# A change to a kernel

A Trainium2 kernel in raw Bass. Each change is traced through the code before it is run; then its result is given, and at the end why.

## The inputs

From the reference program:

~~~python
D_MODEL = 1024
BATCH = 1
SEQ = 2048
DEPTH = 1
DEC_BATCH = 1
DEC_SEQ = 64
PAST_LEN = 128
CHUNK = 64
MIX_WIDTH = D_MODEL
ATTN_WIDTH = MIX_WIDTH // 2
POOL_WIDTH = MIX_WIDTH - ATTN_WIDTH
HEAD_DIM = 64
N_HEADS = ATTN_WIDTH // HEAD_DIM
POOL_WINDOWS = (2, 4, 8, 16)
N_POOL_GROUPS = len(POOL_WINDOWS)
POOL_GROUP = POOL_WIDTH // N_POOL_GROUPS
POOL_HIST = max(POOL_WINDOWS) - 1
Q_BLOCK = 128
EPS = 1e-6
IN_COLS = 4 * ATTN_WIDTH + N_HEADS + 2 * POOL_WIDTH
kernel_name = "fox_pool_hybrid_stream_step"
_drawn_inputs = setup_inputs
def setup_inputs(seed: int = 0) -> dict:
    key = jax.random.key(seed)
    ks = jax.random.split(key, 20)
    f32 = jnp.float32
    D = D_MODEL
    nrm = lambda k, s: jax.random.normal(k, s, f32)
    return {
        "x_prompt": nrm(ks[0], (BATCH, SEQ, D)),
        "x_sample": nrm(ks[1], (DEC_BATCH, DEC_SEQ, D)),
        "c_prompt": nrm(ks[2], (BATCH, D)),
        "c_sample": nrm(ks[3], (DEC_BATCH, D)),
        "cache_k": nrm(ks[4], (DEPTH, DEC_BATCH, PAST_LEN, N_HEADS, HEAD_DIM)),
        "cache_v": nrm(ks[5], (DEPTH, DEC_BATCH, PAST_LEN, N_HEADS, HEAD_DIM)),
        "cache_logf": jax.nn.log_sigmoid(nrm(ks[6], (DEPTH, DEC_BATCH, PAST_LEN, N_HEADS)) + 2.0),
        "state_pool": nrm(ks[7], (DEPTH, DEC_BATCH, POOL_HIST, POOL_WIDTH)),
        "norm_g": 1.0 + 0.05 * nrm(ks[8], (DEPTH, D)),
        "w_ada": 0.3 * D ** -0.5 * nrm(ks[9], (DEPTH, D, 3 * D)),
        "b_ada": 0.02 * nrm(ks[10], (DEPTH, 3 * D)),
        "w_in": D ** -0.5 * nrm(ks[11], (DEPTH, D, IN_COLS)),
        "b_f": 0.1 * nrm(ks[12], (DEPTH, N_HEADS)),
        "w_pool": POOL_GROUP ** -0.5 * nrm(ks[13], (DEPTH, N_POOL_GROUPS, POOL_GROUP, POOL_GROUP)),
        "pool_scale": 1.0 + 0.1 * nrm(ks[14], (DEPTH, POOL_WIDTH)),
        "w_out": MIX_WIDTH ** -0.5 * nrm(ks[15], (DEPTH, MIX_WIDTH, D)),
        "final_g": 1.0 + 0.05 * nrm(ks[16], (D,)),
    }
def setup_inputs(seed=0):
    import zlib
    import numpy as np
    out = dict(_drawn_inputs(seed))
    spreads = {}
    factors = {'cache_k': 8.0, 'cache_v': 8.0, 'cache_logf': 8.0, 'state_pool': 8.0, 'pool_scale': 7.873}
    for name, (base, spread) in spreads.items():
        noise = np.random.default_rng([zlib.crc32(name.encode()), seed]).standard_normal(out[name].shape)
        drawn = base * np.exp(spread * noise) if base else spread * noise
        out[name] = __import__('jax').numpy.asarray(drawn.astype(out[name].dtype))
    for name, factor in factors.items():
        out[name] = (out[name] * factor).astype(out[name].dtype)
    return out
~~~

## The kernel

This version passes the check below. Parts that the changes do not touch are left out, as marked.

~~~python
from contextlib import ExitStack
import concourse.bass as bass
from concourse import mybir
F32 = mybir.dt.float32
F32R = mybir.dt.float32r
BF16 = mybir.dt.bfloat16
ALU = mybir.AluOpType
ACT = mybir.ActivationFunctionType
AX = mybir.AxisListType.X
P = 128
D = 1024
KT = D // P
SEQ = 2048
DEC = 64
PAST = 128
HEADS = 8
DH = 64
PAIRS = HEADS // 2
GROUPS = 4
WINDOWS = (2, 4, 8, 16)
HIST = 15
A = 512
T = SEQ + DEC
TC = T + PAST
NQ = SEQ // P
EPS = 1e-6
SCALE = 1.0 / 8.0
MASKED = -1e30
CHUNKS = [(0, 512), (512, 512), (1024, 512), (1536, 288), (1824, 288)]
NCH = len(CHUNKS)
COL_Q, COL_K, COL_V, COL_AG, COL_F = 0, A, 2 * A, 3 * A, 4 * A
COL_U = COL_F + HEADS
COL_PG = COL_U + A
ROW_CP, ROW_CS, ROW_G, ROW_B, ROW_PS, NROWS = 0, 8, 16, 24, 48, 52
class Scope(ExitStack):
    def __init__(self, nc, tag):
        super().__init__()
        self.nc, self.tag = nc, tag
    def sb(self, name, shape, dt=F32):
        return self.enter_context(self.nc.sbuf_tensor(f"{self.tag}_{name}", shape, dt))
    def ps(self, name, shape, dt=F32):
        return self.enter_context(self.nc.psum_tensor(f"{self.tag}_{name}", shape, dt))
    def sem(self, name):
        return self.enter_context(self.nc.semaphore(f"{self.tag}_{name}"))
def raw(x):
    return x.bitcast(F32)
class Tile:
    def __init__(self, n, kind, g):
        self.n, self.kind, self.g = n, kind, g
        base = {"K": COL_K, "Q": COL_Q, "U": COL_U, "PG": COL_PG, "AG": COL_AG}[kind]
        self.col = base + g * P
        self.split = kind in ("K", "Q")
class Chunk:
    def __init__(self, i, tile, c):
        self.i, self.tile, self.c = i, tile, c
        self.c0, self.n = CHUNKS[c]
class Use:
    def __init__(self, j, slots):
        self.j, self.slot, self.turn = j, j % slots, j // slots
TILE_ORDER = ([("K", 0), ("Q", 0)] + [(kind, g) for g in range(GROUPS) for kind in ("U", "PG")]
              + [(kind, g) for g in range(1, PAIRS) for kind in ("Q", "K")] + [("AG", g) for g in range(PAIRS)])
TILES = [Tile(n, kind, g) for n, (kind, g) in enumerate(TILE_ORDER)]
TILE_CHUNKS = [Chunk(NCH * t.n + c, t, c) for t in TILES for c in range(NCH)]
NT = NQ + 1
PARTS = [(p * 512, 512) for p in range(4)] + [(SEQ, DEC)]
NP = len(PARTS)
U_DEC = HIST + SEQ
U_ALL = U_DEC + HIST + DEC
ACC_RING, M_RING, F_RING, ROW_RING, HL_RING, D_RING = 5, 3, 2, 2, 2, 2
# ... lines 70 to 96 left out
PROJECT_EVENTS = project_events()
def uses(kinds, slots):
    found = [(kind, x) for kind, x in PROJECT_EVENTS if kinds(kind, x)]
    return {(kind, x.i if isinstance(x, Chunk) else x): Use(j, slots) for j, (kind, x) in enumerate(found)}
def chunk_in(kinds):
    return lambda kind, x: kind == "chunk" and x.tile.kind in kinds
M_USES = uses(lambda kind, x: kind in ("cache", "state", "f_sum", "f_turn", "k_rows", "mix", "tails"), M_RING)
F_EV = {}
# ... lines 105 to 110 left out
F_USES = {key: Use(j, F_RING) for key, j in F_EV.items()}
HL_EV = {}
# ... lines 113 to 119 left out
HL_USES = {key: Use(j, HL_RING) for key, j in HL_EV.items()}
ROW_EV = {}
# ... lines 122 to 124 left out
ROW_USES = {key: Use(j, ROW_RING) for key, j in ROW_EV.items()}
SPLIT_CHUNKS = [ch.i for ch in TILE_CHUNKS if ch.tile.split]
PLAIN_CHUNKS = [ch.i for ch in TILE_CHUNKS if not ch.tile.split]
K_CHUNKS = [ch.i for ch in TILE_CHUNKS if ch.tile.kind == "K"]
def stage_project(nc, io, keep, dram):
    ODD = [1.0 / n for n in (15, 13, 11, 9, 7, 5, 3)]
    NM = NT * HEADS
    VC = A + HEADS
    HALF = A // 2
    V_HALF = ((0, HALF + HEADS), (HALF + HEADS, VC))
    GATE_AT = 3
    with Scope(nc, "prj") as s:
        with Scope(nc, "ini") as a:
            ah = a.sb("ah", [P, KT, T])
            al = a.sb("al", [P, KT, T])
# ... lines 140 to 143 left out
        one_b = s.sb("one_b", [P, KT])
# ... lines 145 to 151 left out
        one = s.sb("one", [P, P])
# ... lines 153 to 209 left out
         d_step, d_ok, z_hi, z_lo, fill) = (s.sem(f"t_{n}") for n in names)
        of_out = [s.sem(f"of_out{n}") for n in range(F_RING)]
        row_out = [s.sem(f"row_out{n}") for n in range(ROW_RING)]
        hl_out = [s.sem(f"hl_out{n}") for n in range(HL_RING)]
        cols, ident = keep["cols"], keep["ident"]
        rows = ah[0:NROWS, KT - 1, 528:528 + P]
        slab = al[:, :, 0:2 * D]
        graw = ah[:, :, D:2 * D]
        vraw = ah[:, :, 0:VC]
        mrow = al[0:2, 0, 0:2 * D]
        grow = ah[0:2, 0, D:2 * D]
        gate_b = al[0:2, 1, D:2 * D]
        pair = sc[:, :].rearrange("p (w k) -> p k w", w=2)
        win = io["w_in"][0].rearrange("(k p) n -> p k n", p=P)
        wada = io["w_ada"][0].rearrange("(k p) n -> p k n", p=P)
        GATE_SLOT = (GATE_AT + 2) % 2
        ITEMS = NT + 1
        block = s.enter_context(nc.Block())
        def rows_of(t):
            return DEC if t == NQ else P
        def token_rows(name, t):
            return io[f"{name}_prompt"][0, 0, t * P:(t + 1) * P] if t < NQ else io[f"{name}_sample"][0, 0]
        def turn_slot(t):
            return t % 2 if t < GATE_AT + 2 else (t + 1) % 2
        def v_slot(t):
            return (t + 1) % 2
        def v_uses(t):
            return (t + 1) // 2
        def split_slots(t, even):
            v = vs[:, v_slot(t), :, :].rearrange("p (a g e) c -> p a g e c", a=2, e=2)
            return (v[:, :, :, 0, 0:DH], v[:, :, :, 1, DH:P]) if even else (v[:, :, :, 0, DH:P], v[:, :, :, 1, 0:DH])
        def heads(x):
            v = x.rearrange("p a (g e d) -> p a g e d", e=2, d=DH)
            return v[:, :, :, 0, :], v[:, :, :, 1, :]
        def v_full_of(t):
            return vf[:, v_slot(t), :].rearrange("p (a c) -> p a c", a=2)
        def u_pieces(c0, n):
            prompt = min(n, max(0, SEQ - c0))
            pieces = [(HIST + c0, 0, prompt)] if prompt else []
            return pieces + ([(U_DEC + HIST + c0 + prompt - SEQ, prompt, n - prompt)] if prompt < n else [])
        def k_blocks(ch):
            end = min(ch.n, SEQ - ch.c0)
            blocks = [(o, min(P, end - o)) for o in range(0, end, P)]
            return blocks + ([(end, ch.n - end)] if end < ch.n else [])
        def k_groups(ch):
            blocks = k_blocks(ch)
            whole = sum(1 for o, n in blocks if n == P)
            return [(0, P, whole)] + [(b, n, 1) for b, (o, n) in enumerate(blocks) if n < P]
        def k_dst(ch, b, n, count):
            off, _ = k_blocks(ch)[b]
            tok, ch_cols = ch.c0 + off, slice(ch.tile.g * 2, ch.tile.g * 2 + 2)
            if tok >= SEQ:
                return io["k_sample"][0, 0, tok - SEQ:tok - SEQ + n, ch_cols, :].rearrange("(b q) h d -> q b (h d)", b=1)
            return io["k_prompt"][0, 0, tok:tok + n * count, ch_cols, :].rearrange("(b q) h d -> q b (h d)", b=count)
        def row_dmas(key):
            kind, x = key
            return {"k_rows": len(k_groups(TILE_CHUNKS[x])) if kind == "k_rows" else 0, "z": 0, "tails": 1}[kind]
        def row_free(key):
            use = ROW_USES[key]
            return 16 * sum(row_dmas(k) for k, v in ROW_USES.items() if v.slot == use.slot and v.j < use.j)
        def row_z(key):
            before = [k for k, v in ROW_USES.items() if v.j == ROW_USES[key].j - ROW_RING and k[0] == "z"]
            return before[0][1][0] * NP + before[0][1][1] + 1 if before else 0
        def of_ags(use):
            return 16 * sum(1 for k, v in F_USES.items() if v.slot == use.slot and v.j < use.j
                            and k not in ("cache", "state") and TILE_CHUNKS[k].tile.kind == "AG")
        def of_before(use):
            return next((k for k, v in F_USES.items() if v.j == use.j - F_RING), None)
        def m_wait(eng, sem, key, ahead):
            eng.wait_ge(sem, M_USES[key].j + ahead)
        def store_v(sp, t):
            n, b = rows_of(t), v_slot(t)
            sp.wait_ge(vf_ok, t + 1)
            sp.dma_start(token_rows("v", t).rearrange("s h d -> s (h d)"), vf[0:n, b, :]).then_inc(v_out[b], 16)
            sp.wait_ge(vlo_ok, t + 2)
            sp.dma_start(dram["v"][t, 0:n, :], raw(vs[0:n, b, :, :]).rearrange("p h c -> p (h c)")).then_inc(vs_out[b], 16)
        def load_weights(sp, n):
            if n >= 1:
                sp.wait_ge(wt_lo, n)
            else:
                sp.wait_ge(xn_ok, NT)
            sp.dma_start(wraw[:, :, :], win[:, :, TILES[n].col:TILES[n].col + P]).then_inc(wt_in, 16)
        def store_chunk(sp, ch):
            t, cs = ch.tile, slice(ch.c0, ch.c0 + ch.n)
            if t.split:
                use = HL_USES[ch.i]
                name = "k" if t.kind == "K" else "q"
                sp.wait_ge(free_d, SPLIT_CHUNKS.index(ch.i) + 1)
                sp.dma_start(dram[name][t.g, 0, :, cs], raw(ohi[use.slot][:, 0:ch.n])).then_inc(hl_out[use.slot], 16)
                sp.dma_start(dram[name][t.g, 1, :, cs], raw(olo[use.slot][:, 0:ch.n])).then_inc(hl_out[use.slot], 16)
            elif t.kind == "AG":
                use = F_USES[ch.i]
                sp.wait_ge(free_a, PLAIN_CHUNKS.index(ch.i) + 1)
                sp.dma_start(dram["ag"][t.g, :, cs], of[use.slot][:, 0:ch.n]).then_inc(of_out[use.slot], 16)
        @block.sync
        def _(sp):
            small = [("c_prompt", ROW_CP, KT), ("c_sample", ROW_CS, KT), ("norm_g", ROW_G, KT),
                     ("b_ada", ROW_B, 24), ("pool_scale", ROW_PS, GROUPS)]
            for name, r, n in small:
                sp.dma_start(rows[r:r + n, :], io[name].rearrange("a (k p) -> (a k) p", p=P)).then_inc(rows_in, 16)
            for k in range(KT):
                sp.dma_start(slab[:, k, :], wada[:, k, 0:2 * D]).then_inc(ada_in[k], 16)
            for n, k in enumerate((slice(0, 4), slice(4, 8))):
                sp.dma_start(vraw[:, k, 0:HALF], win[:, k, COL_V:COL_V + HALF]).then_inc(vw_in[n], 16)
                sp.dma_start(vraw[:, k, HALF:HALF + HEADS], win[:, k, COL_F:COL_F + HEADS]).then_inc(vw_in[n], 16)
                sp.dma_start(vraw[:, k, HALF + HEADS:VC], win[:, k, COL_V + HALF:COL_V + A]).then_inc(vw_in[n], 16)
            sp.dma_start(vf[:, v_slot(-1), :], io["cache_v"][0, 0].rearrange("s h d -> s (h d)")).then_inc(cv_in, 16)
            sp.dma_start(bfb[:, :], io["b_f"][0].partition_broadcast(P)).then_inc(small_in, 16)
            sp.dma_start(pastf[:, :], io["cache_logf"][0, 0]).then_inc(small_in, 16)
            for k in range(0, KT, 2):
                sp.dma_start(graw[:, k:k + 2, :], wada[:, k:k + 2, 2 * D:]).then_inc(g_in, 16)
            sp.wait_ge(m_full, 1)
            sp.dma_start(gate_b, io["b_ada"][:, 2 * D:].partition_broadcast(2)).then_inc(gb_in, 16)
            b = v_slot(-1)
            sp.wait_ge(vlo_ok, 1)
            sp.dma_start(dram["v"][NT, :, :], raw(vs[:, b, :, :]).rearrange("p h c -> p (h c)")).then_inc(vs_out[b], 16)
            for t in range(NT):
                if t == GATE_AT:
                    sp.wait_ge(g_ok, 2)
                    sp.dma_start(dram["gate"][:, :], grow).then_inc(g_out, 16)
                if t == NT - 2:
                    load_weights(sp, 0)
                store_v(sp, t)
            sp.wait_ge(v_full, NT)
            sp.dma_start(of[F_USES["cache"].slot][:, :], io["cache_k"][0, 0].rearrange("s h d -> s (h d)")).then_inc(ck_in, 16)
            sp.dma_start(of[F_USES["state"].slot][0:HIST, :], io["state_pool"][0, 0]).then_inc(sp_in, 16)
            for kind, x in PROJECT_EVENTS:
                if kind == "weights":
                    load_weights(sp, x)
# ... lines 339 to 341 left out
                elif kind == "state":
# ... lines 343 to 350 left out
                    sp.dma_start(sa[:, 0:GROUPS * P].rearrange("p (g c) -> p g c", g=GROUPS),
                                 io["w_pool"][0].rearrange("g c d -> c g d")).then_inc(wp_in, 16)
                elif kind == "f_turn":
                    sp.wait_ge(f_ok, 1)
                    sp.dma_start(io["logf_prompt"][0, 0].rearrange("(t p) h -> p t h", p=P), lf[:, 0:NQ, :]).then_inc(f_out, 16)
                    sp.dma_start(io["logf_sample"][0, 0], lf[0:DEC, NQ, :]).then_inc(f_out, 16)
                    sp.wait_ge(f_part, 5)
                    m_wait(sp, m_free, ("f_turn", 0), 1)
                    hi, (lo, nhi, nlo) = raw(fhi[:, :, :]), (fr[:, i, :, :] for i in range(3))
                    for r, (q, k) in enumerate(((hi, None), (None, nhi), (lo, None), (None, nlo))):
                        for name, x in (("fq", q), ("fk", k)):
                            src = one[:, :] if x is None else x[:, 0, :]
                            sp.dma_start(dram[f"{name}p"][r].rearrange("h (t p) -> (h t) p", p=P), src).then_inc(f_out, 16)
                            src = one[0:HEADS, 0:DEC] if x is None else x[0:HEADS, 1, 0:DEC]
                            sp.dma_start(dram[f"{name}d"][r, :, 0:DEC], src).then_inc(f_out, 16)
                        src = one[0:HEADS, :] if k is None else k[HEADS:2 * HEADS, 1, :]
                        sp.dma_start(dram["fkd"][r, :, DEC:DEC + PAST], src).then_inc(f_out, 16)
                elif kind == "k_rows":
                    use = ROW_USES["k_rows", x.i]
# ... lines 370 to 373 left out
                elif kind == "z":
                    use, (g, p) = HL_USES[x], x
                    p0, w = PARTS[p]
                    sp.wait_ge(z_lo, g * NP + p + 1)
                    for part, src in enumerate((ohi, olo)):
                        sp.dma_start(dram["z"][part, PAIRS + g, :, p0:p0 + w], raw(src[use.slot][:, 0:w])).then_inc(hl_out[use.slot], 16)
                elif kind == "tails":
                    use = ROW_USES["tails", x]
                    m_wait(sp, m_free, ("tails", x), 1)
                    dst = io["pool_prompt"][0, 0] if x == 0 else io["pool_sample"][0, 0]
                    sp.dma_start(dst, row[use.slot][0:HIST, :]).then_inc(row_out[use.slot], 16)
            store_chunk(sp, TILE_CHUNKS[-1])
            sp.wait_ge(g_out, 16)
            sp.wait_ge(f_out, 16 * 22)
            for n in range(2):
                sp.wait_ge(hl_out[n], 32 * sum(1 for v in HL_USES.values() if v.slot == n))
                sp.wait_ge(of_out[n], 16 * sum(1 for k, v in F_USES.items() if v.slot == n and k not in ("cache", "state")
                                               and TILE_CHUNKS[k].tile.kind == "AG"))
                sp.wait_ge(row_out[n], 16 * sum(row_dmas(k) for k, v in ROW_USES.items() if v.slot == n))
        @block.gpsimd
        def _(pool):
            pool.memset(ident[:, :], 0.0).then_inc(const, 1)
            pool.memset(keep["mask"][:, :], 0.0).then_inc(const, 1)
            pool.memset(one[:, :], 1.0).then_inc(const, 1)
            pool.wait_ge(const, 3)
# ... lines 399 to 404 left out
            pool.wait_ge(const, 6)
            pool.tensor_copy(keep["identb"][:, :], ident[:, :]).then_inc(const, 1)
            pool.memset(fx[:, :, :], 0.0).then_inc(fill, 1)
            for g, w in enumerate(WINDOWS):
# ... lines 409 to 418 left out
                                   ALU.subtract).then_inc(wt_lo, 1)
        @block.tensor
        def _(pe):
            def turn(t):
                n, b = rows_of(t), turn_slot(t)
                pe.wait_ge(xn_ok, t + 1)
                if t == GATE_AT + 2:
                    pe.wait_ge(hf_ok, KT * t)
                elif t == GATE_AT + 3:
                    pe.wait_ge(g_ok, 2)
                elif t >= 2:
                    pe.wait_ge(hf_ok, KT * (t - 1))
                for k in range(KT):
                    mm = pe.transpose(xps[b][:, k * P:k * P + n], xn[0:n, t % 2, k * P:(k + 1) * P], ident[0:n, 0:n])
                mm.then_inc(xturn, 1)
            def gate():
                pe.wait_ge(g_in, 64)
                pe.wait_ge(hf_ok, KT * (GATE_AT + 1))
                for n in range(2):
                    for k in range(KT):
                        mm = pe.matmul(xps[GATE_SLOT][0:2, n * 512:(n + 1) * 512], pair[:, k, :], graw[:, k, n * 512:(n + 1) * 512],
                                       start=(k == 0), stop=(k == KT - 1))
                mm.then_inc(g_full, 1)
            def value(t):
                n = rows_of(t)
                pe.wait_ge(lo_ok, t + 1)
                if t >= 2:
                    pe.wait_ge(vlo_ok, t)
                ts = slice(t * P, t * P + n)
                for k in range(KT):
                    if t == 0:
                        pe.wait_ge(w_lo, k + 1)
                    for h, w in ((hhi, vhi_w), (hhi, vlo_w), (hlo, vhi_w)):
                        for half, (a0, a1) in enumerate(V_HALF):
                            mm = pe.matmul(vps[t % 2][0:n, half, 0:a1 - a0], h[:, k, ts], w[:, k, a0:a1],
                                           start=(k == 0 and h is hhi and w is vhi_w), stop=(k == KT - 1 and h is hlo))
                mm.then_inc(v_full, 1)
            pe.wait_ge(rows_in, 80)
            pe.wait_ge(const, 4)
            pe.transpose(ada[0][:, 0:NROWS], rows[:, :], ident[0:NROWS, 0:NROWS]).then_inc(turned, 1)
            pe.wait_ge(silu_ok, 1)
            for k in range(KT):
                pe.wait_ge(ada_in[k], 16)
                for n in range(4):
                    mm = pe.matmul(ada[n][0:2, :], pair[:, k, :], slab[:, k, n * 512:(n + 1) * 512],
                                   start=(k == 0), stop=(k == KT - 1))
            mm.then_inc(m_full, 1)
            turn(0)
            pe.wait_ge(m_row, 4)
            for n in range(2 * KT):
                mm = pe.transpose(ada[0][:, 2 * n:2 * n + 2], mrow[:, n * P:(n + 1) * P], ident[0:2, 0:2])
            mm.then_inc(m_col, 1)
            turn(1)
            for t in range(NT):
                if t == GATE_AT:
                    gate()
                if t + 2 < NT:
                    turn(t + 2)
                value(t)
            for kind, x in PROJECT_EVENTS:
# ... lines 479 to 512 left out
                elif kind == "f_sum":
                    pe.wait_ge(f_ok, 2)
                    NF = NQ * HEADS
# ... lines 516 to 520 left out
                elif kind == "f_turn":
                    m_wait(pe, m_free, ("f_sum", 0), 1)
                    pe.transpose(bank[:, 0:P], fs[:, 0:P], ident[:, :])
                    pe.transpose(bank[0:2 * HEADS, P:2 * P], fs[:, P:P + 2 * HEADS], ident[:, :]).then_inc(m_done, 1)
                elif kind == "k_rows":
                    pe.wait_ge(kf_ok, K_CHUNKS.index(x.i) + 1)
# ... lines 527 to 544 left out
        def _(act):
            def load_x(t):
                if t >= NT:
                    return
                n = rows_of(t)
                if t >= 2:
                    act.wait_ge(xn_ok, t - 1)
                src = io["x_prompt"][0, t * P:(t + 1) * P, :] if t < NQ else io["x_sample"][0]
                act.dma_start(xt[0:n, t % 2, :], src).then_inc(x_in[t % 2], 16)
            def square(t):
                n = rows_of(t)
                act.wait_ge(x_in[t % 2], 16 * (t // 2 + 1))
                if t >= 1:
                    act.wait_ge(sq, t)
                act.activation(junk[0:n, :], xt[0:n, t % 2, :], ACT.Square, accum_out=st[0:n, 0, t:t + 1]).then_inc(sq, 1)
            def root(t):
                n = rows_of(t)
                act.wait_ge(var, 2 * t + 2)
                act.activation(st[0:n, 3, t:t + 1], st[0:n, 2, t:t + 1], ACT.Sqrt).then_inc(rs, 1)
            def norm(t):
                n = rows_of(t)
                if t >= 2:
                    act.wait_ge(xturn, t - 1)
                act.wait_ge(nr, 3 * t + 3)
                act.activation(xn[0:n, t % 2, :], xt[0:n, t % 2, :], ACT.Copy, scale=st[0:n, 5, t:t + 1]).then_inc(xn_ok, 1)
                load_x(t + 2)
            def high(t):
                n = rows_of(t)
                act.wait_ge(hf_ok, KT * (t + 1))
                if t == KT:
                    act.wait_ge(g_out, 16)
                act.activation(hhi[:, :, t * P:t * P + n], hf[:, t % 2, :].rearrange("p (k c) -> p k c", k=KT)[:, :, 0:n],
                               ACT.Copy).then_inc(hi_ok, 1)
            def values(t):
                n, b = rows_of(t), v_slot(t)
                if t >= 0:
                    src = vps[t % 2][0:n, :, 0:HALF]
                    act.wait_ge(v_full, t + 1)
                    if t >= 1:
                        act.wait_ge(v_out[b], 16 * (v_uses(t) - (b == 0)))
                    act.activation(v_full_of(t)[0:n], src, ACT.Copy).then_inc(vf_ok, 1)
                else:
                    act.wait_ge(cv_in, 16)
                    src = v_full_of(t)
                if t >= 1:
                    act.wait_ge(vs_out[b], 16 * v_uses(t))
                for d, x in zip(split_slots(t, True), heads(src)):
                    last = act.activation(d[0:n], x, ACT.Copy)
                last.then_inc(vhi_ok, 1)
            def weights(n):
                act.wait_ge(wt_in, 16 * (n + 1))
                if n >= 2:
                    act.wait_ge(full, NCH * (n - 1))
                act.activation(whi[n % 2][:, :, :], wraw[:, :, :], ACT.Copy).then_inc(wt_hi, 1)
            load_x(0)
            load_x(1)
            act.wait_ge(cols_ok, 1)
            act.activation(sc[:, :], cols[:, ROW_CP:ROW_CP + 2 * KT], ACT.Silu).then_inc(silu_ok, 1)
            for t in range(2):
                square(t)
                root(t)
                norm(t)
            square(2)
            root(2)
            for k in range(KT):
                if k % 4 == 0:
                    act.wait_ge(vw_in[k // 4], 48)
                act.activation(vhi_w[:, k, :], vraw[:, k, :], ACT.Copy).then_inc(w_hi, 1)
            act.wait_ge(m_full, 1)
            for n in range(2):
                act.activation(mrow[:, n * 512:(n + 1) * 512], ada[n][0:2, :], ACT.Copy).then_inc(m_row, 1)
            norm(2)
            square(3)
            root(3)
            high(0)
            values(-1)
            for t in range(NT):
                if t + 3 < NT:
                    norm(t + 3)
                if t + 1 < NT:
# ... lines 625 to 631 left out
            act.wait_ge(f_step, 3)
            act.activation(lx[:, 1, :], lx[:, 0, :], ACT.Exp, scale=-1.0).then_inc(f_exp, 1)
            mixed = 0
            for kind, x in PROJECT_EVENTS:
                if kind == "weights":
                    weights(x)
                elif kind == "chunk":
# ... lines 639 to 649 left out
                    if t.kind == "K":
                        act.activation(of[use.slot][:, 0:x.n], src, ACT.Copy).then_inc(kf_ok, 1)
                    elif t.kind == "AG":
                        act.activation(of[use.slot][:, 0:x.n], src, ACT.Silu).then_inc(free_a, 1)
# ... lines 654 to 665 left out
                    if t.split:
                        use = HL_USES[x.i]
                        if use.turn:
                            act.wait_ge(hl_out[use.slot], 32 * use.turn)
                        act.activation(ohi[use.slot][:, 0:x.n], src, ACT.Copy, scale=SCALE if t.kind == "Q" else 1.0).then_inc(split_hi, 1)
                elif kind == "cache":
                    use = HL_USES["cache"]
                    m_wait(act, m_done, ("cache", 0), 1)
                    if use.turn:
                        act.wait_ge(hl_out[use.slot], 32 * use.turn)
                    act.activation(ohi[use.slot][:, :], mps[M_USES["cache", 0].slot][:, :], ACT.Copy).then_inc(z_hi, 1)
                elif kind == "f_turn":
                    m_wait(act, m_done, ("f_turn", 0), 1)
                    act.wait_ge(v_out[0], 16 * (NT // 2))
                    bank = mps[M_USES["f_turn", 0].slot]
                    act.activation(fhi[:, 0, :], bank[:, 0:P], ACT.Copy).then_inc(f_hi, 1)
                    act.activation(fhi[0:2 * HEADS, 1, :], bank[0:2 * HEADS, P:2 * P], ACT.Copy).then_inc(f_hi, 1)
                elif kind == "z":
                    use, w = HL_USES[x], PARTS[x[1]][1]
                    m_wait(act, m_free, ("mix", x), 1)
                    act.wait_ge(hl_out[use.slot], 32 * use.turn)
                    act.activation(ohi[use.slot][:, 0:w], row[ROW_USES["z", x].slot][:, 0:w], ACT.Copy).then_inc(z_hi, 1)
        @block.vector
        def _(dve):
            def stats(t):
                n = rows_of(t)
                r = [st[0:n, i, t:t + 1] for i in range(6)]
                dve.wait_ge(sq, t + 1)
                dve.tensor_scalar(r[1], r[0], 1.0 / D, EPS, ALU.mult, ALU.add).then_inc(var, 1)
                dve.wait_ge(var, 2 * t + 1)
                dve.reciprocal(r[2], r[1]).then_inc(var, 1)
                dve.wait_ge(rs, t + 1)
                dve.tensor_scalar(r[4], r[3], r[3], r[1], ALU.mult, ALU.mult).then_inc(nr, 1)
                dve.wait_ge(nr, 3 * t + 1)
                dve.tensor_scalar(r[5], r[4], -0.5, 1.5, ALU.mult, ALU.add).then_inc(nr, 1)
                dve.wait_ge(nr, 3 * t + 2)
                dve.tensor_scalar(r[5], r[5], r[3], None, ALU.mult).then_inc(nr, 1)
            def modulate(t):
                n = rows_of(t)
                which = 0 if t < NQ else 1
                dve.wait_ge(xturn, t + 1)
                if t >= 2:
                    dve.wait_ge(lo_ok, t - 1)
                src = xps[turn_slot(t)]
                for k in range(KT):
                    dve.tensor_scalar(hf[:, t % 2, k * P:k * P + n], src[:, k * P:k * P + n],
                                      keep["scale"][:, k, which:which + 1], keep["shift"][:, k, which:which + 1],
                                      ALU.mult, ALU.add).then_inc(hf_ok, 1)
            def lows(t):
                n = rows_of(t)
                src = vps[t % 2][0:n, :, 0:HALF] if t >= 0 else v_full_of(t)
                dve.wait_ge(vhi_ok, t + 2)
                if t >= 0:
                    last = dve.tensor_tensor(fx[0:n, :, t], vps[t % 2][0:n, 0, HALF:HALF + HEADS], bfb[0:n, :], ALU.add)
                if t == NT - 1:
                    last.then_inc(f_step, 1)
                for d, x, hi in zip(split_slots(t, False), heads(src), split_slots(t, True)):
                    last = dve.tensor_tensor(d[0:n], x, raw(hi[0:n]), ALU.subtract)
                last.then_inc(vlo_ok, 1)
# ... lines 725 to 727 left out
                def step(ins):
                    d_count[0] += 1
                    ins.then_inc(d_step, 1)
                    dve.wait_ge(d_step, d_count[0])
# ... lines 732 to 761 left out
            dve.wait_ge(turned, 1)
            dve.tensor_copy(cols[:, :], ada[0][:, 0:NROWS]).then_inc(cols_ok, 1)
            dve.wait_ge(cols_ok, 1)
            dve.tensor_scalar(one_b[:, :], cols[:, ROW_B + KT:ROW_B + 2 * KT], 1.0, None, ALU.add).then_inc(ab, 1)
            stats(0)
            stats(1)
            stats(2)
            for k in range(KT):
                dve.wait_ge(w_hi, k + 1)
                dve.tensor_tensor(vlo_w[:, k, :], vraw[:, k, :], raw(vhi_w[:, k, :]), ALU.subtract).then_inc(w_lo, 1)
            dve.wait_ge(m_full, 1)
            for n in range(2, 4):
                dve.tensor_copy(mrow[:, n * 512:(n + 1) * 512], ada[n][0:2, :]).then_inc(m_row, 1)
            dve.wait_ge(ab, 1)
            dve.wait_ge(m_col, 1)
            cps = ada[0][:, 0:4 * KT].rearrange("p (a k w) -> p a k w", a=2, w=2)
            wide = [P, KT, 2]
            dve.tensor_tensor(keep["shift"][:, :, :], cps[:, 0], cols[:, ROW_B:ROW_B + KT].unsqueeze(2).broadcast_to(wide),
                              ALU.add).then_inc(ab, 1)
            dve.tensor_tensor(keep["scale"][:, :, :], cps[:, 1], one_b[:, :].unsqueeze(2).broadcast_to(wide), ALU.add).then_inc(ab, 1)
            dve.wait_ge(ab, 3)
            dve.tensor_tensor(keep["scale"][:, :, :], keep["scale"][:, :, :],
                              cols[:, ROW_G:ROW_G + KT].unsqueeze(2).broadcast_to(wide), ALU.mult).then_inc(ab, 1)
            dve.wait_ge(ab, 4)
            modulate(0)
            stats(3)
            modulate(1)
            lows(-1)
            dve.wait_ge(small_in, 32)
            dve.tensor_copy(lf[:, NT, :], pastf[:, :]).then_inc(f_ok, 1)
            for t in range(NT):
                if t == GATE_AT:
                    dve.wait_ge(g_full, 1)
                    dve.wait_ge(gb_in, 16)
                    for n in range(2):
                        cs = slice(n * 512, (n + 1) * 512)
                        dve.tensor_tensor(grow[:, cs], xps[GATE_SLOT][0:2, cs], gate_b[:, cs], ALU.add).then_inc(g_ok, 1)
                if t + 4 < NT:
                    stats(t + 4)
                if t + 2 < NT:
                    modulate(t + 2)
                lows(t)
            x = fx[:, :, :].rearrange("p h t -> p (h t)")
            ax, e, sq_, q, mn = (lx[:, i, :] for i in range(5))
            count = 1
            def step(ins):
                nonlocal count
                count += 1
                ins.then_inc(f_step, 1)
                dve.wait_ge(f_step, count)
# ... lines 812 to 905 left out
    def __init__(self, index, head, groups):
        self.index, self.head, self.groups = index, head, groups
        self.rows = slice(4 * groups[0], 4 * groups[-1] + 4)
        self.pair, self.e = divmod(head, 2)
        self.blocks, self.pieces, self.units, self.outs = [], [], [], []
class Block:
    def __init__(self, step, row, m, q0, w0, k0, n, b, mask0, last):
        self.step, self.row, self.m, self.q0 = step, row, m, q0
        self.w0, self.k0, self.n, self.b = w0, k0, n, b
        self.mask0, self.last = mask0, last
class Piece:
    def __init__(self, step, c, row, m, part, w0, n):
        self.step, self.c, self.row, self.m, self.part, self.w0, self.n = step, c, row, m, part, w0, n
class Unit:
    def __init__(self, step, out, c, tile, w0, keys, q0, width, skip):
        self.step, self.out, self.c, self.tile, self.w0, self.keys = step, out, c, tile, w0, keys
        self.q0, self.width, self.skip, self.n = q0, width, skip, width - skip
        self.dec = tile >= NQ
        self.first = self.last = False
class Out:
    def __init__(self, step, q0, width):
        self.step, self.q0, self.width, self.cols = step, q0, width, slice(q0, q0 + width)
NR = NQ + 1
PIECE = 1024
STEP_GROUPS = ((0, 1), (2,), (3,))
NG = len(STEP_GROUPS)
STEPS = [Step(NG * h + n, h, groups) for h in range(HEADS) for n, groups in enumerate(STEP_GROUPS)]
BLOCKS, PIECES, UNITS, OUTS = [], [], [], []
def put(table, own, item):
    item.i = len(table)
    table.append(item)
    own.append(item)
    return item
def key_tiles(c):
    whole, edge = list(range(4 * c)), list(range(4 * c, 4 * c + 4))
    return {0: edge, 1: [0] + edge + [1, 2, 3], 2: [0, 1, 2, 3] + edge + [4, 5, 6, 7],
            3: whole[0:8] + edge + whole[8:12]}[c]
def plan(st):
    for c in st.groups:
        for row in range(4 * c + 3, 4 * c - 1, -1):
# ... lines 946 to 970 left out
    def __init__(self, k):
        self.i = k
W_OUT = [Slice(k) for k in range(KT)]
S_RING, T_RING, W_RING, O_RING = 3, 3, 6, 2
LAST_PIECE = {u.i: max(p.i for p in u.step.pieces if p.c == u.c and (p.row == NQ) == u.dec and p.w0 <= u.w0) for u in UNITS}
ROW_END = {(b.step.index, b.row): b.i for b in BLOCKS if b.last}
NEVER = 1 << 40
class Plan:
    PRIORITY = {"PE": ("turn", "score", "value"), "ACT": ("out", "high", "exp", "w_high"), "DVE": ("low", "add", "score", "den", "w_low")}
    def __init__(self):
        self.end, self.next = {}, {}
        self.free = {"PE": 0, "ACT": 0, "DVE": 0}
        self.order = {"PE": [], "ACT": [], "DVE": []}
        self.short = False
        self.tables = {"turn": UNITS, "value": UNITS, "high": UNITS, "low": UNITS, "out": OUTS, "add": OUTS, "exp": PIECES, "den": STEPS,
                       "w_high": W_OUT, "w_low": W_OUT}
    def at(self, what, i):
        return self.end.get((what, i), NEVER) if i >= 0 else 0
    def arrived(self, x, c):
        return 6000 * c if x.step.head == 0 else 0
    def ready(self, engine, kind, x):
        at = self.at
# ... lines 993 to 1052 left out
ORDER = Plan().run()
def stage_finish(nc, io, keep, dram):
    KQ = DH + 4
    NB, NU, NO = len(BLOCKS), len(UNITS), len(OUTS)
    with Scope(nc, "att") as s:
# ... lines 1058 to 1071 left out
            gate = a.sb("gate", [P, 2, D])
            st_ = a.sb("st", [P, 6, NT])
        vt = [s.sb(f"vt{e}", [P, NQ + 2, P], F32R) for e in range(2)]
        SIZES = (4 * 512 + 4 * 1024 + DEC + PAST, 4 * 1536, 4 * SEQ)
        ARENA = SIZES[0] + SIZES[2]
# ... lines 1077 to 1108 left out
        QK, V = 16 * 10, 16 * 3
        NS, NRD = 5, NG + 1
# ... lines 1111 to 1119 left out
        W = [P] * NQ + [DEC]
        wv = io["w_out"][0].rearrange("(k p) n -> p k n", p=P)
        LAST = NS * (PAIRS - 1)
        FIRST_ROWS = [next(b.i for b in BLOCKS if b.row // 4 == c) for c in range(4)]
        FIRST_UNITS = [next(u.i for u in UNITS if u.c == c) for c in range(4)]
        block = s.enter_context(nc.Block())
        def halves(e):
            return (slice(0, DH), slice(DH, P)) if e == 0 else (slice(DH, P), slice(0, DH))
        def weights(st, row, w0, n):
            at = {0: 512 * row, 1: 4 * 512 + (row % 4) * 1024, 2: (row % 4) * 1536, 3: (row % 4) * 2048, 4: 4 * 512 + 4 * 1024}[row // 4]
            at += ARENA - SIZES[st.index % NG] if st.index % 2 else 0
            return wts[0:DEC if row == NQ else P, at + w0:at + w0 + n]
        def rows_done(st):
            return sum(sum(b.last for b in x.blocks) for x in STEPS[:st.index + 1])
        def gates(out):
            return NS * out.step.pair + out.i % NS
        def load_qk(sp, h):
            pair, e = divmod(h, 2)
            lo, hi = e * DH, (e + 1) * DH
            q, k = dram["q"], dram["k"]
            for dst, src in ((qa[e][0:DH, :], q[pair, 0, lo:hi, :]), (qa[e][DH:P, :], q[pair, 1, lo:hi, :]),
                             (ka[e][0:DH, :], k[pair, 0, lo:hi, :]), (ka[e][DH:P, :], k[pair, 0, lo:hi, :]),
                             (qb[e][0:DH, :], q[pair, 0, lo:hi, :]), (kb[e][0:DH, :], k[pair, 1, lo:hi, :]),
                             (qb[e][DH:KQ, 0:SEQ], dram["fqp"][:, h, :]), (qb[e][DH:KQ, SEQ:T], dram["fqd"][:, h, :]),
                             (kb[e][DH:KQ, 0:SEQ], dram["fkp"][:, h, :]), (kb[e][DH:KQ, SEQ:TC], dram["fkd"][:, h, :])):
                sp.dma_start(raw(dst), src).then_inc(qk_in[e], 16)
        def load_v(sp, h):
            e = h % 2
            v = dram["v"][:, :, bass.ts(h, P)]
            sp.dma_start(raw(vt[e][0:DEC, :, :]), v[:, 0:DEC].rearrange("t p c -> p t c")).then_inc(v_in[e], 16)
            for a, b in ((0, NQ), (NQ + 1, NQ + 2)):
                sp.dma_start(raw(vt[e][DEC:P, a:b, :]), v[a:b, DEC:P].rearrange("t p c -> p t c")).then_inc(v_in[e], 16)
        def load_first(eng, c, half):
            q, k = dram["q"][0], dram["k"][0]
            spans = [(512 * c, 512 * c + 512, 512 * c + 512)] + ([(SEQ, T, TC)] if c == 0 else [])
            for a, bq, bk in spans:
                fq, fk = (dram["fqp"][:, 0, a:bq], dram["fkp"][:, 0, a:bk]) if a < SEQ else (dram["fqd"][:, 0, :], dram["fkd"][:, 0, :])
                parts = (((qa[0][0:DH, a:bq], q[0, 0:DH, a:bq]), (qa[0][DH:P, a:bq], q[1, 0:DH, a:bq]),
                          (qb[0][0:DH, a:bq], q[0, 0:DH, a:bq]), (qb[0][DH:KQ, a:bq], fq)),
                         ((ka[0][0:DH, a:bk], k[0, 0:DH, a:bk]), (ka[0][DH:P, a:bk], k[0, 0:DH, a:bk]),
                          (kb[0][0:DH, a:bk], k[1, 0:DH, a:bk]), (kb[0][DH:KQ, a:bk], fk)))
                for dst, src in parts[half]:
                    eng.dma_start(raw(dst), src).then_inc(q0_in[c], 16)
        def load_first_v(eng, c):
            v = dram["v"][:, :, 0:P]
            eng.dma_start(raw(vt[0][:, 4 * c:4 * c + 4, :]), v[4 * c:4 * c + 4].rearrange("t p c -> p t c")).then_inc(v0_in[c], 16)
            if c == 0:
                eng.dma_start(raw(vt[0][0:DEC, NQ, :]), v[NQ, 0:DEC]).then_inc(v0_in[c], 16)
                eng.dma_start(raw(vt[0][:, NQ + 1, :]), v[NQ + 1]).then_inc(v0_in[c], 16)
        def recs(st):
            return 16 * sum(len(x.groups) + (0 in x.groups) - (1 in x.groups) for x in STEPS[:st.index + 1] if x.e == st.e)
        def rec_out(sp, st):
            sp.wait_ge(rec_ok, st.index + 1)
            h, e, r = st.head, st.e, st.rows
            sp.dma_start(dram["rden"][h, P * r.start:P * r.stop].rearrange("(t p) -> p t", p=P),
                         rec[:, e, r], allow_slow_non_contiguous=True).then_inc(rd_out[e], 16)
            if 0 in st.groups:
                sp.dma_start(dram["rden"][h, SEQ:T].rearrange("(p t) -> p t", t=1), rec[0:DEC, e, NQ:NR]).then_inc(rd_out[e], 16)
        def gate_in(sp, st):
            sp.wait_ge(rd_out[0], 16 * NRD * (st.pair + 1))
            sp.wait_ge(rd_out[1], recs(st))
            for out in st.outs:
                n = gates(out)
                if n >= 2:
                    sp.wait_ge(g_lo, n - 1)
                sp.dma_start(ag[n % 2][:, 0:out.width], dram["ag"][st.pair, :, out.cols]).then_inc(rb_in[n % 2], 16)
                for e in range(2):
                    sp.dma_start(rb[n % 2][halves(e)[0], 0:out.width],
# ... lines 1188 to 1190 left out
        def gate_out(sp, n):
            out = [x for x in OUTS if x.step.e == 1][n]
            sp.wait_ge(g_lo, n + 1)
            for part, z in enumerate((zhi, zlo)):
                sp.dma_start(dram["z"][part, out.step.pair, :, out.cols], raw(z[n % 2][:, 0:out.width])).then_inc(z_out[n % 2], 16)
        def z_gate(t):
            order = [out.q0 for out in OUTS if out.step.pair == PAIRS - 1 and out.step.e == 1]
            return LAST + order.index(SEQ if t == NQ else 512 * (t // 4))
        def load_token(sp, t):
            b, n, c0, g = t % 2, W[t], t * P, z_gate(t)
            if t >= 2:
                sp.wait_ge(full1, t - 1)
            sp.wait_ge(z_out[g % 2], 32 * (g // 2 + 1))
            for part, (z, z_pair) in enumerate(((zh, 0), (zl, 1))):
                sp.dma_start(raw(z[b][:, :, 0:n]), dram["z"][z_pair, :, :, c0:c0 + n].rearrange("k p c -> p k c")).then_inc(z_in[b], 16)
            if t >= 2:
                sp.wait_ge(yr, 2 * (t - 1))
            sp.dma_start(xr[0:n, b, :], io["x_prompt"][0, c0:c0 + n, :] if t < NQ else io["x_sample"][0]).then_inc(x_in[b], 16)
# ... lines 1209 to 1458 left out
_IN = ["x_prompt", "x_sample", "c_prompt", "c_sample", "cache_k", "cache_v", "cache_logf", "state_pool",
       "norm_g", "w_ada", "b_ada", "w_in", "b_f", "w_pool", "pool_scale", "w_out", "final_g"]
_OUT = [("y_prompt", (1, SEQ, D)), ("y_sample", (1, DEC, D)),
# ... lines 1462 to 1465 left out
_SCRATCH = {"v": [NQ + 2, P, HEADS * P], "k": [PAIRS, 2, P, TC], "q": [PAIRS, 2, P, T], "ag": [PAIRS, P, T],
            "fqp": [4, HEADS, SEQ], "fqd": [4, HEADS, DEC], "fkp": [4, HEADS, SEQ], "fkd": [4, HEADS, DEC + PAST],
            "gate": [2, D], "z": [2, KT, P, T], "rden": [HEADS, T]}
def build(nc, io):
    dram = {n: nc.dram_tensor(f"scratch_{n}", s, F32, kind="Internal").ap() for n, s in _SCRATCH.items()}
    with Scope(nc, "keep") as s:
        keep = {
            "ident": s.sb("ident", [P, P]), "identb": s.sb("identb", [P, P], BF16), "mask": s.sb("mask", [P, P], BF16),
            "cols": s.sb("cols", [P, NROWS]),
            "shift": s.sb("shift", [P, KT, 2]), "scale": s.sb("scale", [P, KT, 2]),
        }
        stage_project(nc, io, keep, dram)
        stage_finish(nc, io, keep, dram)
def kernel(**inputs):
# ... lines 1480 to 1483 left out
    arrays, io = {}, {}
    for name in _IN:
        a = np.ascontiguousarray(inputs[name])
        arrays[f"in_{name}"] = a
        io[name] = nc.dram_tensor(f"in_{name}", a.shape, mybir.dt.from_np(a.dtype), kind="ExternalInput").ap()
    for name, shape in _OUT:
        io[name] = nc.dram_tensor(f"out_{name}", shape, F32, kind="ExternalOutput").ap()
# ... lines 1491 to 1494 left out
~~~

## The check

Each version is built for the chip and then run in the instruction-level simulator with its race detector on. The run must end, and the outputs must be finite and agree with the reference within bounds. A version can fail by a data race, a semaphore race, a deadlock, NaN or inf, wrong values, a read of memory that it has not written, or a refusal by the build. The simulator fills memory that was never written with NaN and refuses most reads of bytes that still belong to an earlier tile.

## Change 1, to the kernel above

~~~diff
--- before.py
+++ after.py
@@ -216,9 +216,10 @@
         slab = al[:, :, 0:2 * D]
         graw = ah[:, :, D:2 * D]
         vraw = ah[:, :, 0:VC]
-        mrow = al[0:2, 0, 0:2 * D]
-        grow = ah[0:2, 0, D:2 * D]
-        gate_b = al[0:2, 1, D:2 * D]
+        QUAD = [slice(32 * n, 32 * n + 2) for n in range(4)]
+        mrow = [al[QUAD[n], 0, n * 512:(n + 1) * 512] for n in range(4)]
+        grow = [ah[QUAD[n], 0, D + n * 256:D + (n + 1) * 256] for n in range(4)]
+        gate_b = [al[QUAD[n], 1, D + n * 256:D + (n + 1) * 256] for n in range(4)]
         pair = sc[:, :].rearrange("p (w k) -> p k w", w=2)
         win = io["w_in"][0].rearrange("(k p) n -> p k n", p=P)
         wada = io["w_ada"][0].rearrange("(k p) n -> p k n", p=P)
@@ -319,14 +320,17 @@
             for k in range(0, KT, 2):
                 sp.dma_start(graw[:, k:k + 2, :], wada[:, k:k + 2, 2 * D:]).then_inc(g_in, 16)
             sp.wait_ge(m_full, 1)
-            sp.dma_start(gate_b, io["b_ada"][:, 2 * D:].partition_broadcast(2)).then_inc(gb_in, 16)
+            for n in range(4):
+                bias = io["b_ada"][:, 2 * D + n * 256:2 * D + (n + 1) * 256]
+                sp.dma_start(gate_b[n], bias.partition_broadcast(2)).then_inc(gb_in, 16)
             b = v_slot(-1)
             sp.wait_ge(vlo_ok, 1)
             sp.dma_start(dram["v"][NT, :, :], raw(vs[:, b, :, :]).rearrange("p h c -> p (h c)")).then_inc(vs_out[b], 16)
             for t in range(NT):
                 if t == GATE_AT:
-                    sp.wait_ge(g_ok, 2)
-                    sp.dma_start(dram["gate"][:, :], grow).then_inc(g_out, 16)
+                    for n in range(4):
+                        sp.wait_ge(g_ok, n + 1)
+                        sp.dma_start(dram["gate"][:, n * 256:(n + 1) * 256], grow[n]).then_inc(g_out, 16)
                 if t == NT - 2:
                     load_weights(sp, 0)
                 store_v(sp, t)
@@ -383,7 +387,7 @@
                     dst = io["pool_prompt"][0, 0] if x == 0 else io["pool_sample"][0, 0]
                     sp.dma_start(dst, row[use.slot][0:HIST, :]).then_inc(row_out[use.slot], 16)
             store_chunk(sp, TILE_CHUNKS[-1])
-            sp.wait_ge(g_out, 16)
+            sp.wait_ge(g_out, 64)
             sp.wait_ge(f_out, 16 * 22)
             for n in range(2):
                 sp.wait_ge(hl_out[n], 32 * sum(1 for v in HL_USES.values() if v.slot == n))
@@ -425,7 +429,7 @@
                 if t == GATE_AT + 2:
                     pe.wait_ge(hf_ok, KT * t)
                 elif t == GATE_AT + 3:
-                    pe.wait_ge(g_ok, 2)
+                    pe.wait_ge(g_ok, 4)
                 elif t >= 2:
                     pe.wait_ge(hf_ok, KT * (t - 1))
                 for k in range(KT):
@@ -434,9 +438,10 @@
             def gate():
                 pe.wait_ge(g_in, 64)
                 pe.wait_ge(hf_ok, KT * (GATE_AT + 1))
-                for n in range(2):
-                    for k in range(KT):
-                        mm = pe.matmul(xps[GATE_SLOT][0:2, n * 512:(n + 1) * 512], pair[:, k, :], graw[:, k, n * 512:(n + 1) * 512],
+                for k in range(KT):
+                    for n in range(4):
+                        cs = slice(n * 256, (n + 1) * 256)
+                        mm = pe.matmul(xps[GATE_SLOT][QUAD[n], cs], pair[:, k, :], graw[:, k, cs],
                                        start=(k == 0), stop=(k == KT - 1))
                 mm.then_inc(g_full, 1)
             def value(t):
@@ -460,13 +465,14 @@
             for k in range(KT):
                 pe.wait_ge(ada_in[k], 16)
                 for n in range(4):
-                    mm = pe.matmul(ada[n][0:2, :], pair[:, k, :], slab[:, k, n * 512:(n + 1) * 512],
+                    mm = pe.matmul(ada[n][QUAD[n], :], pair[:, k, :], slab[:, k, n * 512:(n + 1) * 512],
                                    start=(k == 0), stop=(k == KT - 1))
             mm.then_inc(m_full, 1)
             turn(0)
             pe.wait_ge(m_row, 4)
             for n in range(2 * KT):
-                mm = pe.transpose(ada[0][:, 2 * n:2 * n + 2], mrow[:, n * P:(n + 1) * P], ident[0:2, 0:2])
+                q = n // 4
+                mm = pe.transpose(ada[0][:, 2 * n:2 * n + 2], mrow[q][:, n % 4 * P:(n % 4 + 1) * P], ident[QUAD[q], QUAD[q]])
             mm.then_inc(m_col, 1)
             turn(1)
             for t in range(NT):
@@ -572,7 +578,7 @@
                 n = rows_of(t)
                 act.wait_ge(hf_ok, KT * (t + 1))
                 if t == KT:
-                    act.wait_ge(g_out, 16)
+                    act.wait_ge(g_out, 64)
                 act.activation(hhi[:, :, t * P:t * P + n], hf[:, t % 2, :].rearrange("p (k c) -> p k c", k=KT)[:, :, 0:n],
                                ACT.Copy).then_inc(hi_ok, 1)
             def values(t):
@@ -612,7 +618,7 @@
                 act.activation(vhi_w[:, k, :], vraw[:, k, :], ACT.Copy).then_inc(w_hi, 1)
             act.wait_ge(m_full, 1)
             for n in range(2):
-                act.activation(mrow[:, n * 512:(n + 1) * 512], ada[n][0:2, :], ACT.Copy).then_inc(m_row, 1)
+                act.activation(mrow[n], ada[n][QUAD[n], :], ACT.Copy).then_inc(m_row, 1)
             norm(2)
             square(3)
             root(3)
@@ -771,7 +777,7 @@
                 dve.tensor_tensor(vlo_w[:, k, :], vraw[:, k, :], raw(vhi_w[:, k, :]), ALU.subtract).then_inc(w_lo, 1)
             dve.wait_ge(m_full, 1)
             for n in range(2, 4):
-                dve.tensor_copy(mrow[:, n * 512:(n + 1) * 512], ada[n][0:2, :]).then_inc(m_row, 1)
+                dve.tensor_copy(mrow[n], ada[n][QUAD[n], :]).then_inc(m_row, 1)
             dve.wait_ge(ab, 1)
             dve.wait_ge(m_col, 1)
             cps = ada[0][:, 0:4 * KT].rearrange("p (a k w) -> p a k w", a=2, w=2)
@@ -792,10 +798,9 @@
             for t in range(NT):
                 if t == GATE_AT:
                     dve.wait_ge(g_full, 1)
-                    dve.wait_ge(gb_in, 16)
-                    for n in range(2):
-                        cs = slice(n * 512, (n + 1) * 512)
-                        dve.tensor_tensor(grow[:, cs], xps[GATE_SLOT][0:2, cs], gate_b[:, cs], ALU.add).then_inc(g_ok, 1)
+                    dve.wait_ge(gb_in, 64)
+                    for n in range(4):
+                        dve.tensor_tensor(grow[n], xps[GATE_SLOT][QUAD[n], n * 256:(n + 1) * 256], gate_b[n], ALU.add).then_inc(g_ok, 1)
                 if t + 4 < NT:
                     stats(t + 4)
                 if t + 2 < NT:
~~~

### Trace

1. Inventory of the diff, in order.
- Views: `mrow`, `grow` and `gate_b` become lists of four, at partitions 0, 32, 64 and 96, two rows each. `mrow` pieces have 512 columns, the others 256.
- SP: four loads add 64 to `gb_in`. Four stores wait `g_ok` 1 to 4 and add 64 to `g_out`. The final wait is 64.
- PE: `turn(6)` waits `g_ok` 4. `gate()` makes four column groups in `xps[1]`. The ada matmuls write `ada[n][QUAD[n], :]`. Sixteen transposes read `mrow[q]` and `ident[QUAD[q], QUAD[q]]`, and write `ada[0]`.
- ACT: `high(8)` waits `g_out` 64. The `mrow` copies for n = 0, 1 move to partitions 0 and 32.
- DVE: the `mrow` copies for n = 2, 3 move to 64 and 96. Four gate adds replace two.

2. Semaphore totals. `gb_in` receives 4*16 = 64, and DVE waits for 64, the whole total, so no partial DMA completion can satisfy it. `g_ok` now receives four increments of 1, all from DVE, and SP waits 1, 2, 3, 4. `g_out` receives 64, and ACT at t = 8 and SP at the end both wait 64. `m_row` still gets two from ACT and two from DVE, and PE waits 4. These counts close.

3. Could the new waits form a cycle? SP loads `gate_b` after `m_full`, before its token loop. PE runs `gate()` at t = 3, needing `hf_ok` 32, which DVE reached with `modulate(3)` in its t = 1 trip. DVE then waits `g_full` 1 and `gb_in` 64, both supplied without SP reaching its own t = 3 branch. SP stores the gate after `store_v(2)`, which needs `vlo_ok` 4, given by DVE at t = 2. No cycle in the printed lines.

4. Ada matmul shapes. `pair[:, k, :]` is [128, 2], so the output is two partitions by 512 columns. `ada[3][96:98, :]` starts at column tile 96. The Trainium skill's TensorE page allows output starts 0, 32, 64 and 96. Each n has its own `ada` tensor and 512 fp32 fill one bank. For k = 0 each group starts once; for k = 7 each stops. All share row range 0 to 127, so these are column tiles only.

5. Does interleaving the gate groups destroy a partial sum? `xps[1]` columns 0:256 and 256:512 share one bank, 512:768 and 768:1024 the next. At k = 0, n = 1 starts in the same bank as n = 0, but on partitions 32:34 against 0:2. The PSUM page of the Trainium skill measures the cleared zone as bank by written quadrant, and calls groups in different quadrants of a bank independent. For k = 1 to 7 each adds into its own quadrant. Different column tiles may also access one bank together. The suspicion closes.

6. Slot reuse of `xps`. `gate()` waits `hf_ok` 32, so tile 3 in slot 1 is consumed. `turn(5)` goes to slot (5+1)%2 = 0. `turn(6)` goes to slot 1 and waits `g_ok` 4, after the last DVE read. Closed.

7. Bytes under the views. `mrow[3]` is `al[96:98, 0, 1536:2048]`, inside `slab`; its writers wait `m_full`, so every slab matmul is done. `grow[3]` is `ah[96:98, 0, 1792:2048]`, inside `graw`, and DVE writes it after `g_full`, which sits on the last gate matmul. `gate_b[3]` occupies `al[96:98, 1, 1792:2048]`, loaded after `m_full`. The wider partition footprint keeps the former columns. `high(8)` begins at column 1024 and waits for all gate stores. The allocations of `hhi` and `hlo` are left out; nothing is claimed about them.

8. Engine operands. The DVE add for n = 3 reads PSUM 96:98 and SBUF 96:98 and writes 96:98; it has one PSUM and one SBUF input. The two-SBUF-input quadrant hang does not apply. Copies keep the same partitions on both sides. The stores fill `dram["gate"]` columns 0 to 1023 in quarters. Legal and complete.

9. Transpose values. n = 0 reads `mrow[0]` columns 0:128; n = 7 reads `mrow[1]` columns 384:512, old columns 896:1024; n = 15 reads `mrow[3]` columns 384:512, old 1920:2048. `ident[96:98, 96:98]` is a diagonal 2x2 block. Outputs are `ada[0][:, 2n:2n+2]`, covering 0:32, exactly what `cps` reads. The arithmetic mapping is right.

10. Which part of the array does each transpose use? The contraction has two partitions, starting at 32q, so the row tile comes from the input start: row 0 for n = 0 to 3, 32 for 4 to 7, 64 for 8 to 11, 96 for 12 to 15. Every output is `ada[0][:, ...]`, all 128 partitions of a single bank. Before the change every input began at partition 0, hence one row tile.

11. What separates n = 3 from n = 4? The loop holds only `mm = pe.transpose(...)`; the `pe.wait_ge(m_row, 4)` precedes the whole loop and `m_col` is raised only after n = 15. The same gap is between 7 and 8, and between 11 and 12. Queue order makes matmuls start and finish in order, but does it keep them apart? The TensorE page says distinct row tiles run concurrently, about 4 ns between starts. The PSUM page of the Trainium skill says different row tiles cannot access one bank at once and that software must synchronise them. Its measured failures include wrong sums even at one or two columns, and error 1004 at four or more. Disjoint columns do not help, since the conflict is by bank and quadrant. This suspicion stays open as a fault: an unordered PSUM bank conflict at n = 3 and n = 4.

12. Other neighbours. `turn(0)` lies before the transposes but has full-height input and writes `xps`, a different tensor. `turn(1)` likewise writes `xps`. DVE reads `ada[0]` only after `m_col`, by which time the last transpose is complete. The ACT read of `ada[0]` and the DVE reads of `ada[2]` and `ada[3]` are closed by `m_row` 4.

13. Weighing. Semaphores, accumulation, addresses and values all close. What remains is the row-tile change at each of three boundaries in one bank, with no wait. It appears in the first stage, ahead of every other new gate access. The doubt is whether a two-column overlap between instructions of one engine is reported; if it is not, the values agree. The forecast is a bank conflict in the `mrow` transposes.

Verdict before the run: it fails with a data race (chance of passing: 45 in 100).

### Result

The version failed with a data race.

~~~text
PsumBankConflict: PSUM bank conflict (core 0): PE WRITE(ada_acc0) and the earlier PE WRITE(ada_acc0) both use PSUM bank 4, partitions 0-31, and nothing orders them: the earlier instruction is PE instruction #45 and engine PE is only synchronized with PE instructions through #33. PSUM collision: two Tensor Engine matmuls from different row tiles (stationary operands at SBUF partitions 0 and 32, tiling mode 32x128) write the same PSUM bank quadrant (partitions 0-127 and 0-127) without ordering. The PE array runs different row tiles of one tiling mode concurrently; on trn2 this is NRT error 1004 (PSUM_COLLISION) at 4 or more fp32 columns per matmul and silently wrong sums at 1-2 columns.
Prior Instruction I-734 :  PE Matmult out=[dt.float32@ada_acc0_set+6:[[512, 128], [1, 2]]] in=[dt.float32@keep_ident_set:[[128, 2], [1, 2]], dt.float32@ini_al_set+384:[[16896, 2], [1, 128]]] start_tensor_calc=True stop_tensor_calc=True is_transpose=True tile_size=(32, 128) tile_position=(0, 0) 
Current Instruction I-735 :  PE Matmult out=[dt.float32@ada_acc0_set+8:[[512, 128], [1, 2]]] in=[dt.float32@keep_ident_set+4128:[[128, 2], [1, 2]], dt.float32@ini_al_set+541184:[[16896, 2], [1, 128]]] start_tensor_calc=True stop_tensor_calc=True is_transpose=True tile_size=(32, 128) tile_position=(32, 0) 
~~~

## Trying a fix

Step 11 found this fault. I-734 and I-735 are its n = 3 and n = 4, writing `ada_acc0` in bank 4 from row tiles 0 and 32. A repair can put a completion wait at each of the three tile changes; that leaves `cps` unchanged.

~~~diff
--- before.py
+++ after.py
@@ -212,4 +212,5 @@
         row_out = [s.sem(f"row_out{n}") for n in range(ROW_RING)]
         hl_out = [s.sem(f"hl_out{n}") for n in range(HL_RING)]
+        row_tile = s.sem("row_tile")
         cols, ident = keep["cols"], keep["ident"]
         rows = ah[0:NROWS, KT - 1, 528:528 + P]
@@ -473,5 +474,9 @@
             for n in range(2 * KT):
                 q = n // 4
+                if q and n % 4 == 0:
+                    pe.wait_ge(row_tile, q)
                 mm = pe.transpose(ada[0][:, 2 * n:2 * n + 2], mrow[q][:, n % 4 * P:(n % 4 + 1) * P], ident[QUAD[q], QUAD[q]])
+                if q < 3 and n % 4 == 3:
+                    mm.then_inc(row_tile, 1)
             mm.then_inc(m_col, 1)
             turn(1)
~~~

Transposes 3, 7 and 11 each raise `row_tile` on completion, and PE waits for 1, 2 and 3 before 4, 8 and 12. Each wait has its increment ahead of it on the same engine, so no cycle arises. Transpose 15 still raises only `m_col`. The patch takes one more semaphore, and a fault in the new column-tile matmuls could still have been hidden; the printed lines show none, so passing is likely. Chance of passing: 88 in 100.

The patched version passed the check.

The run confirms that completion waits at the three tile changes satisfy the check, and the check found no further fault; the patched version was not run on a chip. The patch cures the fault and keeps the quadrant layout. It gives up any overlap between transposes of neighbouring row tiles at those changes. Separate banks for the row tiles would be another place to mend. No wait was tested alone.

## Why change 1 failed

The rule comes from the PSUM page of the Trainium skill: different row tiles of one tiling mode must not write one bank quadrant unordered, and software has to supply the order. Before the change all `mrow` inputs began at partition 0, so the sixteen transposes shared one row tile and queue order was enough.

A chip may be harmed too: at two columns the page's matmul measurement gives silently wrong sums. These transposes were not run on a chip.

The trace in hindsight. The forecast was right. Steps 10 and 11 decided it, and both hold. Step 12 is wrong in the letter that DVE reads `ada[0]` only after `m_col`: DVE also copies `ada[0][:, 0:NROWS]` into `cols` after `turned`, but that read ends before PE passes `silu_ok`, so it cannot meet these transposes. Step 13 puts the transposes "ahead of every other new gate access", which the code does not ensure: SP's four `gate_b` loads wait only for `m_full` and are not ordered after the transposes. The conflict does not depend on this. The result settles the doubt in step 13 about "whether a two-column overlap between instructions of one engine is reported": it is. The boundaries n = 7 to 8 and n = 11 to 12 have the same form, though the message names only the first; the patched version orders all three. Step 7 set aside the left-out allocations of `hhi` and `hlo`. The closings in steps 2 to 9 are consistent with the patched version, which passed with the quadrant layout and the gate code unchanged.

To carry over. When a change moves small matmul or transpose inputs to other partition quadrants, work out each instruction's row tile from its SBUF start, and check that instructions from different row tiles of one tiling mode do not write the same quadrant of a PSUM bank without a completion wait or an explicit drain between them.
